# A change to a kernel

A Trainium2 kernel in Tile for eight cores. Each change is traced through the code before it is run; then its result is given, and at the end why.

## The inputs

From the reference program:

~~~python
D_MODEL = 1024
BATCH = 1
SEQ = 256
DEPTH = 2
DEC_BATCH = 1
DEC_SEQ = 2048
PAST_LEN = 256
GRID_W = 64
N_HEADS = 8
N_KV_HEADS = 2
HEAD_DIM = D_MODEL // 16
ATTN_W = N_HEADS * HEAD_DIM
KV_W = N_KV_HEADS * HEAD_DIM
CONV_W = D_MODEL // 4
POOL_W = D_MODEL // 4
POOL_WINDOWS = (2, 4, 8, 16)
POOL_GROUP = POOL_W // len(POOL_WINDOWS)
MIX_W = ATTN_W + CONV_W + POOL_W
SPLIT_SIZES = (ATTN_W, KV_W, KV_W, ATTN_W, CONV_W, CONV_W, CONV_W, CONV_W, POOL_W, POOL_W)
IN_W = sum(SPLIT_SIZES)
SPLIT_IDX = [int(i) for i in np.cumsum(SPLIT_SIZES)[:-1]]
CONV_K = 3
ROPE_THETA = 10000.0
Q_BLOCK = 128
EPS = 1e-6
kernel_name = "hybrid_dit_parallel_heads_step"
_drawn_inputs = setup_float32
def setup_float32(seed: int = 0) -> dict:
    key = jax.random.key(0)
    ks = jax.random.split(key, 20)
    f32 = jnp.float32
    nrm = lambda k, shape, s: jax.random.normal(k, shape, f32) * s
    return {
        "x_prompt": nrm(ks[0], (BATCH, SEQ, D_MODEL), 1.0),
        "x_sample": nrm(ks[1], (DEC_BATCH, DEC_SEQ, D_MODEL), 1.0),
        "cache_k": nrm(ks[2], (DEC_BATCH, DEPTH, PAST_LEN, N_KV_HEADS, HEAD_DIM), 1.0),
        "cache_v": nrm(ks[3], (DEC_BATCH, DEPTH, PAST_LEN, N_KV_HEADS, HEAD_DIM), 1.0),
        "c": nrm(ks[4], (DEC_BATCH, D_MODEL), 1.0),
        "c_ctx": nrm(ks[5], (D_MODEL,), 1.0),
        "norm_g": 1.0 + nrm(ks[6], (DEPTH, D_MODEL), 0.05),
        "w_ada": nrm(ks[7], (DEPTH, D_MODEL, 3 * D_MODEL), 0.5 * D_MODEL ** -0.5),
        "b_ada": nrm(ks[8], (DEPTH, 3 * D_MODEL), 0.02),
        "w_in": nrm(ks[9], (DEPTH, D_MODEL, IN_W), D_MODEL ** -0.5),
        "q_norm_g": 1.0 + nrm(ks[10], (DEPTH, HEAD_DIM), 0.05),
        "k_norm_g": 1.0 + nrm(ks[11], (DEPTH, HEAD_DIM), 0.05),
        "conv_w": nrm(ks[12], (DEPTH, CONV_K, CONV_W), CONV_K ** -0.5),
        "conv_b": nrm(ks[13], (DEPTH, CONV_W), 0.02),
        "pool_w": nrm(ks[14], (DEPTH, len(POOL_WINDOWS), POOL_GROUP, POOL_GROUP), POOL_GROUP ** -0.5),
        "pool_scale": 1.0 + nrm(ks[15], (DEPTH, POOL_W), 0.1),
        "w_out": nrm(ks[16], (DEPTH, MIX_W, D_MODEL), MIX_W ** -0.5),
        "final_g": 1.0 + nrm(ks[17], (D_MODEL,), 0.05),
    }
def setup_float32(seed=0):
    import zlib
    import numpy as np
    out = dict(_drawn_inputs(seed))
    spreads = {}
    factors = {'cache_k': 8.0, 'cache_v': 8.0, 'q_norm_g': 8.0, 'conv_b': 8.0, 'pool_scale': 4.511}
    for name, (base, spread) in spreads.items():
        noise = np.random.default_rng([zlib.crc32(name.encode()), seed]).standard_normal(out[name].shape)
        drawn = base * np.exp(spread * noise) if base else spread * noise
        out[name] = __import__('jax').numpy.asarray(drawn.astype(out[name].dtype))
    for name, factor in factors.items():
        out[name] = (out[name] * factor).astype(out[name].dtype)
    return out
def setup_inputs():
    return {k: jnp.asarray(v).astype(jnp.bfloat16) for k, v in setup_float32(0).items()}
~~~

## The kernel

This version passes the check below. Parts that the changes do not touch are left out, as marked.

~~~python
import numpy as np
import ml_dtypes
from concourse import mybir
import concourse.bass as bass
ACT = mybir.ActivationFunctionType
ALU = mybir.AluOpType
AX = mybir.AxisListType
BF = mybir.dt.bfloat16
F32 = mybir.dt.float32
NC = 8
TS, TP = 256, 32
T = TS + TP
SM, PR = slice(TP, T), slice(0, TP)
# ... lines 14 to 16 left out
GROUPS = [list(range(NC))]
# ... lines 18 to 34 left out
def _tables():
# ... lines 36 to 45 left out
    ic = np.zeros((NC, 128, 2, T), np.float32)
    for gi, win in enumerate((2, 4, 8, 16)):
        for nn, per, off in ((2048, TS, TP), (256, TP, 0)):
# ... lines 49 to 54 left out
    return cs, ic.reshape(NC * 128, 2 * T)
def kernel(tc, ins, outs):
# ... lines 57 to 62 left out
    def after(inst, dep, sync=False):
        kind = mybir.DependencyClass.Sync if sync else mybir.DependencyClass.NoSync
        tc.add_manual_dep(inst.ins, dep.ins.name, mybir.DependencyInfo(kind, mybir.DependencyReason.DATA),
                          reason="order")
    with (
# ... lines 68 to 70 left out
        tc.sbuf_pool(name="wk", bufs=2) as wk,
# ... lines 72 to 75 left out
    ):
        def psA(shape=(128, 2, 512), dt=F32):
            return pA.tile(list(shape), dt, name="psA", tag="A")
        def psM(shape=(128, 512), dt=F32):
            return pM.tile(list(shape), dt, name="psM", tag="M")
        def psV(shape=(128, 512), dt=F32):
            return pV.tile(list(shape), dt, name="psV", tag="V")
        def psP(shape=(128, 512), dt=F32):
            return pP.tile(list(shape), dt, name="psP", tag="P")
# ... lines 85 to 112 left out
        w_parts = {"kv": (512, 256), "q": (0, 512), "u": (2304, 256), "hc": (1280, 256), "cc": (1792, 256),
                   "za": (768, 512), "bc": (1536, 256), "zc": (2048, 256), "zp": (2560, 256)}
        w_place = {"u": ("wX", 0), "hc": ("wX", 256), "cc": ("wX", 512), "zp": ("wX", 768),
                   "za": ("wY", 0), "bc": ("wY", 512), "zc": ("wY", 768)}
        def load_w(l, W, big, names, gate=None):
            for nm in names:
# ... lines 119 to 129 left out
                if gate is not None:
                    after(d, gate, sync=True)
# ... lines 132 to 135 left out
        ps = psM((128, 512), BF)
# ... lines 137 to 142 left out
        nc.vector.tensor_scalar(ec[:], ec[:], 1.0, None, ALU.add)
# ... lines 144 to 148 left out
        nc.vector.tensor_tensor(csil[:, :, 1, :], s2v, csil[:, :, 0, :], ALU.subtract)
        cwh = pv[:, 22:42]
        def params():
            ps = psM((128, 512), BF)
# ... lines 153 to 157 left out
        def modulation(l, first=False):
            ps = psP()
# ... lines 160 to 164 left out
            if first:
# ... lines 166 to 168 left out
            nc.vector.tensor_tensor(ml[:], pj[:, :, 0, :],
                                    pv[:, 16 + 3 * l:19 + 3 * l].unsqueeze(2).to_broadcast([128, 3, 2]), ALU.add)
            last = nc.vector.tensor_tensor(ml[:], pj[:, :, 1, :], ml[:], ALU.add)
# ... lines 172 to 178 left out
            A = cst.tile([128, 8, 2], F32, name=f"A{l}")
            nc.vector.scalar_tensor_tensor(
                A[:], m24[:, 8:16, :], 1.0,
                pv[:, 8 * l:8 + 8 * l].unsqueeze(2).to_broadcast([128, 8, 2]), ALU.add, ALU.mult)
            return (A, m24[:, 0:8, :], m24[:, 16:24, :]), last
        m0, gate0 = modulation(0, first=True)
        mods = [m0]
        Ws, bigs = [{}, {}], [{}, {}]
        load_w(0, Ws[0], bigs[0], ["kv"])
        xT = cst.tile([128, 8, T], F32, name="xT")
        xps = []
        for hb in range(2):
            ps = psA((128, 4, 512), BF)
            for j in range(4):
                b = 4 * hb + j
                nc.tensor.transpose(ps[:, j, PR], xp[:, b * 128:(b + 1) * 128], ident[0:32, 0:32])
                for tb in range(2):
                    nc.tensor.transpose(ps[:, j, TP + tb * 128:TP + (tb + 1) * 128],
                                        xs[:, tb, b * 128:(b + 1) * 128], ident)
            nc.vector.tensor_copy(xT[:, 4 * hb:4 * hb + 4, :], ps[:, :, 0:T])
# ... lines 199 to 201 left out
        KP = [cst.tile([128, 8, TP], BF, name=f"KP_{l}") for l in range(2)]
        VP = [cst.tile([128, 8, TP], BF, name=f"VP_{l}") for l in range(2)]
        HG = [cst.tile([128, 10, 72], BF, name=f"HG_{l}") for l in range(2)]
        Q = [cst.tile([128, 4, TS], BF, name=f"Q{g}") for g in range(2)]
        QP = cst.tile([128, 4, TP], BF, name="QP")
        bdw = []
        def cache_loads(l, dep=None):
            kc = wk.tile([128, 2, 128], BF, name="kc")
# ... lines 210 to 215 left out
            for d in ds:
                if dep is not None:
                    after(d, dep, sync=True)
            return kc
        def cache_tiles(l, kc):
            ps = psP((128, 512), BF)
# ... lines 222 to 240 left out
        load_w(0, Ws[0], bigs[0], ["u", "hc", "cc", "za"], gate0)
        def score_limit():
            ps = psP((128, 4, 64))
# ... lines 244 to 248 left out
            nc.vector.tensor_scalar(lim[:], lim[:], 64.0, -SAFE, ALU.mult, ALU.add)
        lim = cst.tile([1, 2], F32, name="lim")
        def rstd(c0, c1, ps, sq_eng, src=None):
            n = c1 - c0
            for b in range(0, 8, 2):
                sq = wk.tile([128, 2, T], BF, name="sq")
                xv = xT[:, b:b + 2, c0:c1] if src is None else src[b // 4][:, b % 4:b % 4 + 2, c0:c1]
                if sq_eng is nc.scalar:
                    nc.scalar.activation(sq[:, :, 0:n], xv, ACT.Square)
                else:
                    sq_eng.tensor_tensor(sq[:, :, 0:n], xv, xv, ALU.mult)
                for j in range(2):
                    nc.tensor.matmul(ps[:, 0:n], lhsT=ones, rhs=sq[:, j, 0:n], start=(b + j == 0), stop=(b + j == 7))
            rs = wk.tile([128, T], F32, name="rs", bufs=1)
            nc.scalar.activation(rs[:, 0:n], ps[:, 0:n], ACT.Ln, scale=1.0 / 1024, bias=eps_t[:])
            nc.scalar.activation(rs[:, 0:n], rs[:, 0:n], ACT.Exp, scale=-0.5)
            return rs
        def silu(out, z, n):
            e = wk.tile([128, T], F32, name="esl")
# ... lines 268 to 271 left out
        CH = ((0, TP + 128), (TP + 128, T))
        class Layer:
            pass
        def make_layer(l):
            L = Layer()
            W = Ws[l]
            A, SH, GT = mods[l]
            st = {}
            def tiles():
                st["xn"] = lay.tile([128, 8, T], BF, name="xn")
                st["xlo"] = lay.tile([128, 8, TS], BF, name="xlo")
                st["mall"] = lay.tile([128, 2, 2, 4], BF, name="mall")
                st["VL"] = lay.tile([128, 2, 2, 65], BF, name="VL")
                st["KPl"] = lay.tile([128, 64], BF, name="KPl")
                nc.gpsimd.memset(st["VL"][:, :, :, 64:65], 1.0)
                st["KD"] = [[lay.tile([128, 128], BF, name=f"KD{g}{qb}") for g in range(2)] for qb in range(2)]
            def modulate(qb, rs, r0, xn_eng):
                xn = st["xn"]
                c0 = TP + qb * 128
                xm = wk.tile([128, 8, 128], F32, name="xm")
                for b in range(8):
                    nc.vector.scalar_tensor_tensor(xm[:, b], xT[:, b, c0:c0 + 128], A[:, b, 0:1],
                                                   rs[:, c0 - r0:c0 - r0 + 128], ALU.mult, ALU.mult)
                    if xn_eng is nc.scalar:
                        nc.scalar.activation(xn[:, b, c0:c0 + 128], xm[:, b], ACT.Identity, bias=SH[:, b, 0:1])
# ... lines 297 to 307 stand in the diff
                G.tensor_tensor(xq[:], xT[:, :, PR], rs[:, PR].unsqueeze(1).to_broadcast([128, 8, TP]), ALU.mult)
                G.tensor_tensor(xq[:], xq[:], A[:, :, 1:2].to_broadcast([128, 8, TP]), ALU.mult)
                G.tensor_tensor(st["xn"][:, :, PR], xq[:], SH[:, :, 1:2].to_broadcast([128, 8, TP]), ALU.add)
            def group_mm(out, lhs, rhs, first, start, stop):
                i = nc.tensor.matmul(out, lhsT=lhs, rhs=rhs, start=start, stop=stop, skip_group_check=True)
                if first is not None:
                    after(i, first)
                return i
            def headnorm(src, ss, n, gcol):
                sq = wk.tile([128, 512], BF, name="hsq")
                nc.scalar.activation(sq[:, 0:n], src, ACT.Square)
                nc.tensor.matmul(ss, lhsT=blk1, rhs=sq[:, 0:n], start=True, stop=True)
                hr = wk.tile([128, 512], F32, name="hr")
                nc.scalar.activation(hr[:, 0:n], ss, ACT.Ln, scale=1.0 / 64, bias=eps_t[:])
                nc.scalar.activation(hr[:, 0:n], hr[:, 0:n], ACT.Exp, scale=-0.5)
                st["last_hn"] = nc.vector.scalar_tensor_tensor(hr[:, 0:n], src, gcol, hr[:, 0:n], ALU.mult, ALU.mult)
                return hr
            def rope(hn, m, qb):
                n = m * 128
                cv = cs[:, 0:1, qb * 128:(qb + 1) * 128].to_broadcast([128, m, 128])
                sv = cs[:, 1:2, qb * 128:(qb + 1) * 128].to_broadcast([128, m, 128])
                sh = wk.tile([128, 4, 128], F32, name="sh", bufs=1)
                nc.vector.stream_shuffle(sh[:, 0:m, :].rearrange("p m t -> p (m t)"), hn[:, 0:n], SWAP)
                t1 = wk.tile([128, 4, 128], F32, name="t1")
                nc.gpsimd.tensor_tensor(t1[:, 0:m, :], hn[:, 0:n].rearrange("p (m t) -> p m t", m=m), cv, ALU.mult)
                nc.vector.tensor_tensor(sh[:, 0:m, :], sh[:, 0:m, :], sv, ALU.mult)
                nc.vector.tensor_tensor(t1[:, 0:m, :], t1[:, 0:m, :], sh[:, 0:m, :], ALU.add)
                return t1
            gk, gq = pv[:, 52 + l:53 + l], pv[:, 50 + l:51 + l]
            def kv(qb, bank):
                xn, VL, KD = st["xn"], st["VL"], st["KD"][qb]
                s0 = TP + qb * 128
                pk, pvv = bank(), bank()
                for k in range(8):
                    nc.tensor.matmul(pk[:, 0:128], lhsT=W["kv"][:, k, 0:128], rhs=xn[:, k, s0:s0 + 128],
                                     start=(k == 0), stop=(k == 7))
                for k in range(8):
                    nc.tensor.matmul(pvv[:, 0:128], lhsT=xn[:, k, s0:s0 + 128], rhs=W["kv"][:, k, 128:256],
                                     start=(k == 0), stop=(k == 7))
                nc.vector.tensor_copy(VL[:, qb, :, 0:64], pvv[:, 0:128].rearrange("p (g d) -> p g d", g=2))
                hn = headnorm(pk[:, 0:128], pk[:, 128:256], 128, gk)
                t1 = rope(hn, 1, qb)
                for g in range(2):
                    nc.scalar.copy(KD[g][64:128, :], t1[g * 64:g * 64 + 64, 0, :])
                    last = nc.vector.tensor_copy(KD[g][0:64, :], t1[g * 64:g * 64 + 64, 0, :])
                    nc.gpsimd.memset(KD[g][64:65, :], -1.0)
                return last
            def kv_prompt(bank):
                xn, KPl = st["xn"], st["KPl"]
                pk, pvp = bank(), bank()
                for k in range(8):
                    nc.tensor.matmul(pk[:, 0:TP], lhsT=W["kv"][:, k, 0:128], rhs=xn[:, k, PR],
                                     start=(k == 0), stop=(k == 7))
                for k in range(8):
                    nc.tensor.matmul(pvp[:, 0:TP], lhsT=W["kv"][:, k, 128:256], rhs=xn[:, k, PR],
                                     start=(k == 0), stop=(k == 7))
                nc.vector.tensor_copy(KPl[:, 32:64], pvp[:, 0:TP])
                hn = headnorm(pk[:, 0:TP], pk[:, 128:128 + TP], TP, gk)
                nc.vector.tensor_copy(KPl[:, 0:32], hn[:, 0:TP])
# ... lines 367 to 374 left out
            def exchange(halves):
                pairs = []
                for qb in halves:
                    r8 = slice(8 * qb, 8 * qb + 8)
                    for g in range(2):
                        pairs.append((KT[l][g][:, r8, :], st["KD"][qb][g][:]))
                    pairs.append((VA[l][:, r8, :, :].rearrange("p r g e -> p r (g e)"),
                                  st["VL"][:, qb].rearrange("p g e -> p (g e)")))
                send(pairs)
            def query(qb, bank):
                xn, xlo = st["xn"], st["xlo"]
                q0 = qb * 128
                pq, ss = bank(), bank()
                first = None
                for s in range(4):
                    for k in range(8):
                        i = group_mm(pq[:, s * 128:(s + 1) * 128], W["q"][:, k, s * 128:(s + 1) * 128],
                                     xn[:, k, TP + q0:TP + q0 + 128], first, first is None, False)
                        first = first or i
                    for k in range(8):
                        group_mm(pq[:, s * 128:(s + 1) * 128], W["q"][:, k, s * 128:(s + 1) * 128],
                                 xlo[:, k, q0:q0 + 128], first, False, k == 7)
                hn = headnorm(pq[:], ss[:], 512, gq)
                st["hn_inst"] = st["last_hn"]
                t1 = rope(hn, 4, qb)
                for g in range(2):
                    for par in range(2):
                        f = slice(64 * par, 64 * par + 64)
                        hi, lo = Q[g][0:64, par::2, q0:q0 + 128], Q[g][64:128, par::2, q0:q0 + 128]
                        nc.scalar.copy(hi, t1[f, 2 * g:2 * g + 2, :])
                        nc.vector.tensor_tensor(lo, t1[f, 2 * g:2 * g + 2, :], hi, ALU.subtract)
            def query_prompt(bank):
                xn = st["xn"]
                pq = bank()
                for s in range(4):
                    for k in range(8):
                        nc.tensor.matmul(pq[:, s * TP:(s + 1) * TP], lhsT=W["q"][:, k, s * 128:(s + 1) * 128],
                                         rhs=xn[:, k, PR], start=(k == 0), stop=(k == 7))
                hn = headnorm(pq[:, 0:128], pq[:, 128:256], 128, gq)
                hv = hn[:, 0:128].rearrange("p (s t) -> p s t", s=4)
                for g in range(2):
                    for par in range(2):
                        nc.gpsimd.tensor_copy(QP[64 * g:64 * g + 64, par::2, :],
                                              hv[64 * par:64 * par + 64, 2 * g:2 * g + 2, :])
            def set_max(qb, g, mb, bank):
# ... lines 420 to 423 left out
                nc.scalar.copy(Q[g][64:65, :, qb * 128:(qb + 1) * 128],
                                      mr[64:65, :].rearrange("p (h q) -> p h q", h=4))
            def cache_max(qb, bank, mbank, wide):
                mall = st["mall"]
                kk = [KT[l][g][0:64, 16:18, :].rearrange("p b k -> p (b k)") for g in range(2)]
                for g in range(2):
                    for h0 in ((0,) if wide else (0, 2)):
                        sp = bank()
                        nh = 4 if wide else 2
                        for h in range(h0, h0 + nh):
                            o = sp[:, h // 2, (h % 2) * 256:(h % 2) * 256 + 256] if wide else                                 sp[:, (h % 2) * 256:(h % 2) * 256 + 256]
                            nc.tensor.matmul(o, lhsT=Q[g][0:64, h, qb * 128:(qb + 1) * 128], rhs=kk[g],
                                             start=True, stop=True)
                        src = sp[:].rearrange("p a (b k) -> p (a b) k", b=2) if wide else                             sp[:].rearrange("p (b k) -> p b k", b=2)
                        nc.vector.tensor_reduce(mall[:, qb, g, h0:h0 + nh], src, AX.X, ALU.max)
                    set_max(qb, g, mall[:, qb, g, :], mbank)
            def check(bank):
                mn = lay.tile([128, 1], BF, name="mn")
                nc.vector.tensor_reduce(mn[:], st["mall"][:].rearrange("p a g h -> p (a g h)"), AX.X, ALU.min)
                pf = bank()
                nc.tensor.matmul(pf[0:1, 0:128], lhsT=mn[:], rhs=ident, start=True, stop=True)
                mf = lay.tile([1, 1], F32, name="mf")
                nc.vector.tensor_reduce(mf[:], pf[0:1, 0:128], AX.X, ALU.min)
                flag = lay.tile([1, 1], mybir.dt.int32, name="flag")
                nc.vector.tensor_tensor(flag[:], mf[:], lim[:, l:l + 1], ALU.is_lt)
                st["flag"] = flag
            def fallback():
                fv = nc.values_load(st["flag"][:], min_val=0, max_val=1)
                with tc.If(fv > 0):
                    for qb in range(2):
                        for g in range(2):
                            mp = wk.tile([128, 4, 3], F32, name="mp", bufs=1)
                            for h in range(4):
                                for ci, (b0, n) in enumerate(((0, 8), (8, 8), (16, 2))):
                                    sp = psA()
                                    for s in range((n + 3) // 4):
                                        m = min(4, n - 4 * s)
                                        nc.tensor.matmul(
                                            sp[:, s, 0:m * 128], lhsT=Q[g][0:64, h, qb * 128:(qb + 1) * 128],
                                            rhs=KT[l][g][0:64, b0 + 4 * s:b0 + 4 * s + m, :].rearrange(
                                                "p b k -> p (b k)"), start=True, stop=True)
                                    nc.vector.tensor_reduce(mp[:, h, ci:ci + 1], sp[:] if n == 8 else sp[:, 0, 0:256],
                                                            AX.XY if n == 8 else AX.X, ALU.max)
# ... lines 467 to 472 stand in the diff
                    nc.tensor.matmul(out, lhsT=W[w][:, k, b * 128:(b + 1) * 128], rhs=xn[:, k, c0:c1],
                                     start=(k == 0), stop=(k == 7))
            def halo_tiles():
                st["ue"] = lay.tile([128, 2, 320], BF, name="ue")
                st["ce"] = lay.tile([128, 2, 292], BF, name="ce")
                st["hsb"] = lay.tile([128, 2, T], BF, name="hsb")
            def uhc(c0, c1):
                ue, ce, hsb = st["ue"], st["ce"], st["hsb"]
                s0 = max(c0, TP)
                for b in range(2):
                    pu = psM()
                    proj(pu[:, 0:c1 - c0], "u", b, c0, c1)
                    nc.scalar.copy(ue[:, b, 8 + s0 - TP:8 + c1 - TP], pu[:, s0 - c0:c1 - c0])
                    if c0 == 0:
                        nc.scalar.copy(ue[:, b, 280:312], pu[:, PR])
                for b in range(2):
                    ph = psM()
                    proj(ph[:, 0:c1 - c0], "hc", b, c0, c1)
                    nc.scalar.copy(hsb[:, b, c0:c1], ph[:, 0:c1 - c0])
                    pc = psM()
                    proj(pc[:, 0:c1 - c0], "cc", b, c0, c1)
                    nc.vector.tensor_tensor(ce[:, b, 1 + s0 - TP:1 + c1 - TP], pc[:, s0 - c0:c1 - c0],
                                            hsb[:, b, s0:c1], ALU.mult)
                    if c0 == 0:
                        nc.vector.tensor_tensor(ce[:, b, 259:291], pc[:, PR], hsb[:, b, PR], ALU.mult)
            def halos():
                ue, ce = st["ue"], st["ce"]
                HL = lay.tile([128, 4, 18], BF, name="HL")
                for kind, (uc, cc_) in enumerate(((8, 1), (256, 256), (280, 259), (304, 290))):
                    nc.gpsimd.tensor_copy(HL[:, kind, 0:16].rearrange("p (b e) -> p b e", b=2), ue[:, :, uc:uc + 8])
                    nc.gpsimd.tensor_copy(HL[:, kind, 16:18].rearrange("p (b e) -> p b e", b=2),
                                          ce[:, :, cc_:cc_ + 1])
                send([(HG[l][:, 1:9, :], HL[:].rearrange("p k e -> p (k e)")),
                      (KP[l][:], st["KPl"][:, 0:32]), (VP[l][:], st["KPl"][:, 32:64])])
            def gate_tile(w, nb):
                st["s" + w] = lay.tile([128, nb, T], BF, name="s" + w)
            def gate(w, nb, c0, c1):
                for b in range(nb):
                    pz = psM()
                    proj(pz[:, 0:c1 - c0], w, b, c0, c1)
# ... lines 513 to 530 stand in the diff
                    pt = wk.tile([128, 2, 512], BF, name="pt", bufs=4)
                    nc.scalar.activation(pt[:], s_ps[:], ACT.Exp, scale=0.125)
# ... lines 533 to 542 stand in the diff
                nc.vector.tensor_tensor(on[:], po[:, :, 0:64], rl[:].unsqueeze(2).to_broadcast([128, 4, 64]),
                                        ALU.mult)
# ... lines 545 to 550 stand in the diff
                    srcv = HG[l][:, bass.ds(pid + slot, 1), kind * 18:(kind + 1) * 18]
                    nc.vector.tensor_copy(ue[:, :, ucol:ucol + 8],
                                          srcv[:, 0, 0:16].rearrange("p (b e) -> p b e", b=2))
                    nc.vector.tensor_copy(ce[:, :, ccol:ccol + 1],
                                          srcv[:, 0, 16:18].rearrange("p (b e) -> p b e", b=2))
                cv = lay.tile([128, 2, 290], BF, name="cv")
                for b in range(2):
                    w = [cwh[:, l * 6 + k * 2 + b:l * 6 + k * 2 + b + 1] for k in range(3)]
                    cb = cwh[:, 12 + l * 2 + b:13 + l * 2 + b]
                    nc.vector.tensor_scalar(cv[:, b, :], ce[:, b, 1:291], w[1], cb, ALU.mult, ALU.add)
                    nc.vector.scalar_tensor_tensor(cv[:, b, :], ce[:, b, 0:290], w[0], cv[:, b, :], ALU.mult, ALU.add)
                    nc.vector.scalar_tensor_tensor(cv[:, b, :], ce[:, b, 2:292], w[2], cv[:, b, :], ALU.mult, ALU.add)
                    pb = psM()
                    proj(pb[:, 0:T], "bc", b, 0, T)
                    for lo, hi, clo in ((TP, T, 0), (0, TP, 258)):
                        tb_ = wk.tile([128, TS], BF, name="cvb")
                        n = hi - lo
                        nc.vector.tensor_tensor(tb_[:, 0:n], pb[:, lo:hi], cv[:, b, clo:clo + n], ALU.mult)
                        nc.gpsimd.tensor_tensor(mix[:, 4 + b, lo:hi], tb_[:, 0:n], szc[:, b, lo:hi], ALU.mult)
            def pool():
                ue, mix, szp = st["ue"], st["mix"], st["szp"]
                dd = lay.tile([128, 2, T], BF, name="dd")
# ... lines 573 to 575 left out
                G.tensor_tensor(sA[:, :, 0:319], ue[:, :, 0:319], ue[:, :, 1:320], ALU.add)
                G.tensor_tensor(sB[:, :, 0:317], sA[:, :, 0:317], sA[:, :, 2:319], ALU.add)
                wsum = lay.tile([128, 2, T], F32, name="wsum")
                def put(p0, b, src, half):
                    for lo, n, c0 in ((TP, TS, 8), (0, TP, 280)):
# ... lines 581 to 584 left out
                G.tensor_tensor(sA[:, 1, 0:313], sB[:, 1, 0:313], sB[:, 1, 4:317], ALU.add)
                put(0, 1, sA, 4)
                G.tensor_tensor(sB[:, 1, 0:305], sA[:, 1, 0:305], sA[:, 1, 8:313], ALU.add)
                put(64, 1, sB, 8)
                for lo, n, c0 in ((TP, TS, 8), (0, TP, 280)):
                    G.tensor_tensor(dd[:, :, lo:lo + n], wsum[:, :, lo:lo + n], ue[:, :, c0:c0 + n], ALU.subtract)
                for b in range(2):
                    pp = psM()
                    nc.tensor.matmul(pp[:, 0:T], lhsT=bdw[l][:, b, :], rhs=dd[:, b, :], start=True, stop=True)
                    nc.vector.scalar_tensor_tensor(mix[:, 6 + b, :], pp[:, 0:T],
                                                   cwh[:, 16 + l * 2 + b:17 + l * 2 + b], szp[:, b, :],
                                                   ALU.mult, ALU.mult)
            def prompt():
                mix, sza = st["mix"], st["sza"]
                kvps = psP((128, 4, 128), BF)
# ... lines 600 to 607 left out
                for g in range(2):
                    r = slice(64 * g, 64 * g + 64)
                    sp = psP((128, 256))
                    nc.tensor.matmul(sp[:], lhsT=QP[r, :, :].rearrange("p h q -> p (h q)"), rhs=KP[l][r, :, :],
                                     start=True, stop=True)
                    nm = wk.tile([128, 1], F32, name="nm")
                    nc.vector.tensor_reduce(nm[:], sp[:], AX.X, ALU.max)
                    nc.vector.tensor_scalar(nm[:], nm[:], -0.125, None, ALU.mult)
                    pp_ = wk.tile([128, 256], BF, name="ppr")
                    lsum = wk.tile([128, 1], F32, name="lsum")
                    nc.scalar.activation(pp_[:], sp[:], ACT.Exp, scale=0.125, bias=nm[:], accum_out=lsum[:])
                    tp = psP((128, 2, 128), BF)
                    for b in range(2):
                        nc.tensor.transpose(tp[:, b, :], pp_[:, b * 128:(b + 1) * 128], ident)
                    pts = wk.tile([128, 2, 128], BF, name="pts")
                    nc.vector.tensor_copy(pts[:], tp[:])
                    op = psP((128, 64))
# ... lines 625 to 627 left out
                    rl = wk.tile([128, 1], F32, name="rlp")
                    nc.vector.reciprocal(rl[:], lsum[:])
                    o2 = wk.tile([128, 128], BF, name="o2")
# ... lines 631 to 635 left out
                    oc = psP((128, 64))
                    nc.tensor.matmul(oc[:], lhsT=o2[:], rhs=sel, start=True, stop=True)
                    nc.vector.tensor_tensor(mix[:, 2 * g:2 * g + 2, PR], oc[:].rearrange("p (b q) -> p b q", b=2),
                                            sza[:, 2 * g:2 * g + 2, PR], ALU.mult)
            def outproj_a():
                mix = st["mix"]
                c0, c1 = CH[0]
                for b in range(8):
                    py = psM()
                    for k in range(8):
                        nc.tensor.matmul(py[:, c0:c1], lhsT=W["out"][:, k, b * 128:(b + 1) * 128],
                                         rhs=mix[:, k, c0:c1], start=(k == 0), stop=(k == 7))
                    nc.vector.scalar_tensor_tensor(xT[:, b, TP:c1], py[:, TP:c1], GT[:, b, 0:1], xT[:, b, TP:c1],
                                                   ALU.mult, ALU.add)
                    nc.vector.scalar_tensor_tensor(xT[:, b, PR], py[:, PR], GT[:, b, 1:2], xT[:, b, PR],
                                                   ALU.mult, ALU.add)
            def outproj_b(banks):
                mix = st["mix"]
                c0, c1 = CH[1]
                firsts = [None, None]
                ks = (0, 1, 4, 5, 6, 7, 2, 3)
                for part in (ks[:6], ks[6:]):
                    for b in range(8):
                        for k in part:
                            o = banks[b // 4][:, (b % 4) * 128:(b % 4) * 128 + 128]
                            i = group_mm(o, W["out"][:, k, b * 128:(b + 1) * 128], mix[:, k, c0:c1], firsts[b // 4],
                                         firsts[b // 4] is None, k == 3)
                            firsts[b // 4] = firsts[b // 4] or i
                for b in range(8):
# ... lines 665 to 671 stand in the diff
            c0, c1 = CH[tb]
            s0 = max(c0, TP)
            rs = rstd(c0, c1, bank(), sq_eng)
            yT = lay.tile([128, 8, 128], BF, name="yT", tag="xn")
            yTp = lay.tile([128, 8, TP], BF, name="yTp")
            for b in range(8):
                nc.vector.scalar_tensor_tensor(yT[:, b, :], xT[:, b, s0:c1], pv[:, 42 + b:43 + b],
                                               rs[:, s0 - c0:c1 - c0], ALU.mult, ALU.mult)
                if tb == 0:
                    nc.vector.scalar_tensor_tensor(yTp[:, b, :], xT[:, b, PR], pv[:, 42 + b:43 + b], rs[:, PR],
                                                   ALU.mult, ALU.mult)
            ps = bank((128, 8, 128), BF)
            for b in range(8):
                nc.tensor.transpose(ps[:, b, :], yT[:, b, :], ident)
            yt = lay.tile([128, 1280 if tb == 0 else 1024], BF, name=f"yt{tb}", tag=("sA", "sB")[tb])
            nc.vector.tensor_copy(yt[:, 0:1024], ps[:].rearrange("p b c -> p (b c)"))
            yg = wts.tile([128, 8, 1024], BF, name=f"yg{tb}", tag=("wX", "wY")[tb])
            dsts, srcs = [yg[:]], [yt[:, 0:1024]]
            if tb == 0:
# ... lines 691 to 695 left out
                ygp = lay.tile([128, 8, 256], BF, name="ygp", tag="xlo")
# ... lines 697 to 702 left out
                    inc += cc.remote_dma_broadcast_einops(d, s, remote_sem=recv, repeat="R p f -> S p R f")
                cc.wait_inc(recv, inc, acquire=dsts)
            nc.sync.dma_start(out=o_ys[0].rearrange("(r b p) d -> b p r d", r=8, b=2)[tb], in_=yg[:])
            if tb == 0:
                dst = o_yp[0].rearrange("(r t) (hb b c) -> b t r hb c", r=8, hb=2, b=4)
                for b in range(4):
                    for hb in range(2):
                        nc.sync.dma_start(out=dst[b][:, :, hb, :],
                                          in_=ygp[b * 32:(b + 1) * 32, :, hb * 128:(hb + 1) * 128])
        def two(t):
            it = iter((t[:, 0, :], t[:, 1, :]))
            return lambda: next(it)
        L0 = make_layer(0)
        L0.tiles()
        rs0 = rstd(0, T, psV(), nc.scalar, xps)
        xmA = L0.modulate(0, rs0, 0, nc.scalar)
        L0.kv(0, two(psA()))
# ... lines 720 to 735 stand in the diff
        ic = cst.tile([128, 2, T], F32, name="ic")
        gated(ic[:], ic_d[bass.ds(pid * 128, 128), :].rearrange("p (a t) -> p a t", a=2), gq0)
        pool_weights(0, gq0)
        wada.append(wts.tile([128, 8, 384], BF, name="wada", tag="wada"))
        gated(wada[1][:], ins["w_ada"][1].rearrange("(k p) c -> p k c", p=128), gq0)
# ... lines 741 to 759 stand in the diff
        L0.conv()
        L0.gate("zp", 2, 0, T)
        L0.pool()
        L0.prompt()
        m1, _ = modulation(1)
# ... lines 765 to 818 stand in the diff
~~~

## The check

Each version is built for the chip and then run in the instruction-level simulator with its race detector on. The run must end, and the outputs must be finite and agree with the reference within bounds. A version can fail by a data race, a semaphore race, a deadlock, NaN or inf, wrong values, a read of memory that it has not written, or a refusal by the build. The simulator fills memory that was never written with NaN and refuses most reads of bytes that still belong to an earlier tile. Tile gives a tile its slot at its first write; tiles of one tag take their slots in the order in which the code first writes them, while other ready work may be reordered; a deadlock over slots is found when the kernel is built. The race detector takes semaphore waits and drains, with what follows from them, as order. Queue order serves between TensorE's matmuls and transposes, except in the row-tile case below; on another engine it does not order a compute instruction's write after an earlier compute instruction's read, whatever the distance. It also counts as data races, when nothing orders them, two engines on one PSUM bank and 32-partition quadrant, reads included; two matmuls from different row tiles of one tiling mode into one bank and quadrant; and two Pool instructions in which different Q7 cores both read or both write the same 16 partitions, the cores being counted from each operand's start partition. A wait on an engine's compute instruction covers its earlier compute instructions. Most reads of SBUF or PSUM bytes last written under another tensor's name are refused, padding included.

## Change 1, to the kernel above

~~~diff
--- before.py
+++ after.py
@@ -297,11 +297,15 @@
                     else:
                         xn_eng.tensor_scalar(xn[:, b, c0:c0 + 128], xm[:, b], SH[:, b, 0:1], None, ALU.add)
                 return xm
-            def low_part(qb, xm):
+            def low_part(qb, xm, share):
                 c0 = TP + qb * 128
                 for b in range(8):
-                    nc.vector.scalar_tensor_tensor(st["xlo"][:, b, qb * 128:qb * 128 + 128], xm[:, b], SH[:, b, 0:1],
-                                                   st["xn"][:, b, c0:c0 + 128], ALU.add, ALU.subtract)
+                    xl, xh = st["xlo"][:, b, qb * 128:qb * 128 + 128], st["xn"][:, b, c0:c0 + 128]
+                    if share and b >= 5:
+                        nc.gpsimd.tensor_tensor(xm[:, b], xm[:, b], xh, ALU.subtract)
+                        nc.gpsimd.tensor_scalar(xl, xm[:, b], SH[:, b, 0:1], None, ALU.add)
+                    else:
+                        nc.vector.scalar_tensor_tensor(xl, xm[:, b], SH[:, b, 0:1], xh, ALU.add, ALU.subtract)
             def modulate_prompt(rs):
                 xq = wk.tile([128, 8, TP], F32, name="xq", bufs=1)
                 G = nc.gpsimd
@@ -467,6 +471,8 @@
                             mb = wk.tile([128, 4], BF, name="mb", bufs=1)
                             nc.vector.tensor_reduce(mb[:], mp[:], AX.X, ALU.max)
                             set_max(qb, g, mb, psM)
+                    for g in range(2):
+                        unit(0, g)
             def proj(out, w, b, c0, c1):
                 xn = st["xn"]
                 for k in range(8):
@@ -513,18 +519,14 @@
                     silu(st["s" + w][:, b, c0:c1], pz[:, 0:c1 - c0], c1 - c0)
             def mix_tile():
                 st["mix"] = lay.tile([128, 8, T], BF, name="mix")
-            def unit(qb, g, between=None):
-                mix = st["mix"]
-                qs = slice(qb * 128, (qb + 1) * 128)
-                ms = slice(TP + qb * 128, TP + (qb + 1) * 128)
+            def unit_part(qb, g, blocks):
                 vb = psV()
                 po = vb[:, 0:260].rearrange("p (h e) -> p h e", h=4)
-                ot = vb[:, 320:448].bitcast(BF).rearrange("p (b q) -> p b q", b=2)
+                qs = slice(qb * 128, (qb + 1) * 128)
                 first = None
-                order = [16, 17] + list(range(16))
-                for jp in range(9):
+                for jp in range(0, len(blocks), 2):
                     s_ps = psA()
-                    js = order[2 * jp:2 * jp + 2]
+                    js = blocks[jp:jp + 2]
                     for s, j in enumerate(js):
                         nc.tensor.matmul(s_ps[:, s, :], lhsT=KT[l][g][:, j, :], rhs=Q[g][:, :, qs],
                                          start=True, stop=True)
@@ -533,10 +535,21 @@
                     for s, j in enumerate(js):
                         for h in range(4):
                             i = group_mm(po[:, h, :], pt[:, s, h * 128:(h + 1) * 128], VA[l][:, j, g, :], first,
-                                         first is None, jp == 8 and s == 1)
+                                         first is None, j == blocks[-1])
                             first = first or i
-                if between is not None:
-                    between()
+                return vb
+            def unit_save(vb):
+                sv = wk.tile([128, 260], F32, name="sv")
+                nc.vector.tensor_copy(sv[:], vb[:, 0:260])
+                return sv
+            def unit_finish(qb, g, vb, sv=None):
+                mix = st["mix"]
+                ms = slice(TP + qb * 128, TP + (qb + 1) * 128)
+                po = vb[:, 0:260].rearrange("p (h e) -> p h e", h=4)
+                ot = vb[:, 320:448].bitcast(BF).rearrange("p (b q) -> p b q", b=2)
+                if sv is not None:
+                    nc.vector.tensor_tensor(sv[:], sv[:], vb[:, 0:260], ALU.add)
+                    po = sv[:].rearrange("p (h e) -> p h e", h=4)
                 rl = wk.tile([128, 4], F32, name="rl")
                 nc.vector.reciprocal(rl[:], po[:, :, 64])
                 on = wk.tile([128, 4, 64], BF, name="on")
@@ -545,6 +558,9 @@
                 for b in range(2):
                     nc.tensor.transpose(ot[:, b, :], on[:, 2 * b:2 * b + 2, :].rearrange("p h d -> p (h d)"), ident)
                 nc.vector.tensor_tensor(mix[:, 2 * g:2 * g + 2, ms], ot, st["sza"][:, 2 * g:2 * g + 2, ms], ALU.mult)
+            KEYS = [16, 17] + list(range(16))
+            def unit(qb, g):
+                unit_finish(qb, g, unit_part(qb, g, KEYS))
             def conv():
                 ue, ce, mix, szc = st["ue"], st["ce"], st["mix"], st["szc"]
                 for slot, kind, ucol, ccol in ((0, 1, 0, 0), (2, 0, 264, 257), (0, 3, 272, 258), (2, 2, 312, 291)):
@@ -665,7 +681,7 @@
                     nc.vector.scalar_tensor_tensor(xT[:, b, c0:c1], banks[b // 4][:, (b % 4) * 128:(b % 4) * 128 + 128],
                                                    GT[:, b, 0:1], xT[:, b, c0:c1], ALU.mult, ALU.add)
             for k_, f in list(locals().items()):
-                if callable(f) or k_ == "st":
+                if callable(f) or k_ in ("st", "KEYS"):
                     setattr(L, k_, f)
             return L
         def final(tb, bank, sq_eng):
@@ -720,16 +736,14 @@
         xmB = L0.modulate(1, rs0, 0, nc.scalar)
         L0.kv(1, two(psA()))
         L0.exchange((0, 1))
-        L0.low_part(0, xmA)
-        L0.low_part(1, xmB)
+        L0.low_part(0, xmA, True)
         cache_tiles(0, kc0)
         L0.query(0, two(psA()))
         gq0 = L0.st["hn_inst"]
-        L0.query(1, two(psA()))
-        L0.cache_max(0, psA, psV, True)
-        L0.cache_max(1, psA, psV, True)
+        L0.cache_max(0, psA, psP, True)
+        L0.low_part(1, xmB, True)
+        L0.modulate_prompt(rs0)
         score_limit()
-        L0.check(psV)
         load_w(0, Ws[0], bigs[0], ["zc", "bc", "zp"], gq0)
         def gated(out, in_, dep):
             after(nc.sync.dma_start(out=out, in_=in_), dep, sync=True)
@@ -741,19 +755,26 @@
         load_w(0, Ws[0], bigs[0], ["out"], gq0)
         kc1 = cache_loads(1, gq0)
         pool_weights(1, gq0)
-        L0.modulate_prompt(rs0)
-        L0.kv_prompt(psM)
+        L0.mix_tile()
+        v00 = L0.unit_part(0, 0, L0.KEYS)
+        L0.query(1, psM)
+        L0.cache_max(1, psM, psP, False)
+        L0.check(psP)
+        L0.gate_tile("za", 4)
+        L0.gate("za", 4, *CH[0])
+        L0.unit_finish(0, 0, v00)
+        L0.unit(0, 1)
+        L0.kv_prompt(psP)
         L0.halo_tiles()
         L0.uhc(0, T)
         L0.halos()
-        L0.gate_tile("za", 4)
-        L0.gate("za", 4, 0, T)
         L0.query_prompt(psP)
         L0.fallback()
         load_w(1, Ws[1], bigs[1], ["kv", "q", "u", "hc", "cc", "za", "bc", "zc", "zp"])
-        L0.mix_tile()
-        L0.unit(0, 0)
-        L0.unit(0, 1)
+        v10 = L0.unit_part(1, 0, L0.KEYS)
+        L0.gate("za", 4, *CH[1])
+        L0.unit_finish(1, 0, v10)
+        L0.unit(1, 1)
         L0.gate_tile("zc", 2)
         L0.gate_tile("zp", 2)
         L0.gate("zc", 2, 0, T)
@@ -765,54 +786,51 @@
         mods.append(m1)
         cache_tiles(1, kc1)
         L1 = make_layer(1)
-        L0.unit(1, 0)
-        L0.unit(1, 1)
         L0.outproj_a()
         L1.tiles()
         rs1 = rstd(*CH[0], psM(), nc.gpsimd)
         xmA = L1.modulate(0, rs1, 0, nc.gpsimd)
         L1.kv(0, psM)
         L1.exchange((0,))
-        L1.low_part(0, xmA)
+        L1.low_part(0, xmA, False)
+        L1.modulate_prompt(rs1)
         L1.query(0, psM)
-        L1.cache_max(0, psM, psM, False)
-        L1.modulate_prompt(rs1)
-        ob = psA()
-        L0.outproj_b((ob[:, 0, :], ob[:, 1, :]))
-        rs2 = rstd(*CH[1], psV(), nc.scalar)
+        L1.cache_max(0, psM, psP, False)
+        L0.outproj_b((psM(), psM()))
+        rs2 = rstd(*CH[1], psP(), nc.scalar)
         xmB = L1.modulate(1, rs2, CH[1][0], nc.scalar)
-        L1.kv(1, two(psA()))
+        L1.gate_tile("za", 4)
+        L1.gate("za", 4, *CH[0])
+        L1.kv(1, psM)
+        gk1 = L1.st["last_hn"]
         L1.exchange((1,))
-        L1.low_part(1, xmB)
-        L1.query(1, two(psA()))
+        L1.mix_tile()
+        sv = [L1.unit_save(L1.unit_part(0, g, L1.KEYS[0:10])) for g in range(2)]
+        L1.low_part(1, xmB, True)
+        for g in range(2):
+            L1.unit_finish(0, g, L1.unit_part(0, g, L1.KEYS[10:18]), sv[g])
+        L1.query(1, psM)
         gq1 = L1.st["hn_inst"]
-        L1.cache_max(1, psA, psV, True)
-        L1.check(psV)
+        L1.cache_max(1, psM, psP, False)
+        L1.check(psP)
         load_w(1, Ws[1], bigs[1], ["out"], gq1)
         L1.halo_tiles()
-        L1.kv_prompt(psM)
-        L1.uhc(*CH[0])
-        L1.gate_tile("za", 4)
-        L1.gate("za", 4, *CH[0])
-        L1.uhc(*CH[1])
+        L1.kv_prompt(psP)
+        L1.uhc(0, T)
         L1.halos()
+        L1.query_prompt(psP)
         L1.gate("za", 4, *CH[1])
+        L1.fallback()
+        L1.unit(1, 0)
         L1.gate_tile("zc", 2)
+        L1.gate_tile("zp", 2)
         L1.gate("zc", 2, 0, T)
-        L1.query_prompt(psP)
-        L1.fallback()
-        L1.mix_tile()
-        L1.unit(0, 0)
-        L1.unit(0, 1)
         L1.conv()
-        L1.gate_tile("zp", 2)
         L1.gate("zp", 2, 0, T)
         L1.pool()
         L1.prompt()
-        L1.unit(1, 0)
-        L1.unit(1, 1)
         L1.outproj_a()
         final(0, psM, nc.gpsimd)
-        ob = psA()
-        L1.outproj_b((ob[:, 0, :], ob[:, 1, :]))
-        final(1, psV, nc.scalar)
+        L1.unit(1, 1)
+        L1.outproj_b((psM(), psM()))
+        final(1, psP, nc.scalar)
~~~

### Trace

**Step 1. The hunks, in order.**
- `low_part` gains `share`; blocks 5 to 7 go to Pool, `xm` in place, then `xlo`.
- `fallback` ends with `unit(0, g)` inside the `If`: tags V, A, `pt`, `rl`, `on`, and tile `mix`.
- `unit` splits into `unit_part`, `unit_save` (new tag `sv` in `wk`) and `unit_finish`; `KEYS` becomes a layer attribute.
- L0: `query(1)` and its maxima move to psM and psP, `unit_part(0, 0)` starts before them, `gate("za")` splits, `kv_prompt` takes psP, and units of half 1 move ahead of `outproj_a`.
- L1: `outproj_b` takes two psM tiles, half 0 runs in two key ranges, and `unit(1, 1)` follows `final(0)`.

**Step 2. Pool operands in `low_part`.** `nc.gpsimd.tensor_tensor(xm[:, b], xm[:, b], xh, ALU.subtract)` takes float32 and bf16 from SBUF, all from partition 0. Mixed inputs already appear in `dd`, where `wsum` is F32 and `ue` is BF. The next line reads `xm[:, b]` and the `[128,1]` pointer `SH[:, b, 0:1]`, the form used in `modulate`. The Trainium skill's GPSIMD page warns that consecutive Pool instructions are no barrier between cores. Here core k reads only the 16 partitions it wrote, and the dependency is one between tile accesses, for which Tile issues the wait. Values: (xm − xh) + SH against (xm + SH) − xh differs only by float32 rounding, small beside the bf16 low part.

**Step 3. Does anyone still need the old `xm`?** It is overwritten for b = 5, 6, 7. Its other reader is the activation that forms `xn`, and `xh` is that same `xn` block, so the Pool subtract must wait for it anyway. With `xn_eng` on gpsimd (L1, half 0) the call passes `share` False. `xm` has two slots: xmA and xmB of L0 are both finished before L1 writes its own. Closed.

**Step 4. Key ranges.** KEYS = [16, 17, 0..15]. For the full list, `range(0, 18, 2)` gives 9 trips: jp = 0 → 16, 17; jp = 8 → 6, 7; jp = 16 → 14, 15. `stop` is set where `j == blocks[-1]`, that is j = 15, as before. `KEYS[0:10]` = 16, 17, 0..7, 5 trips, last j = 7. `KEYS[10:18]` = 8..15, 4 trips. Their union is all 18 blocks, none twice. Blocks 0 to 7 are `r8` of half 0 and 8 to 15 of half 1; both exchanges precede both ranges in the code. The sums add, because both ranges use the same row 64 of Q as the shift: no `set_max(0, ...)` falls between them.

**Step 5. PSUM bits in the split unit.** The first matmul of a range has start=True, and `after(i, first)` holds the others behind it. By the Trainium skill's PSUM page that clear covers the whole bank, so the other heads find clear bits and overwrite, then accumulate. The four heads fill 4 × 65 = 260 columns, exactly what `unit_save` copies; nothing unwritten is read. The transposes into columns 320:448 clear bits but not data, and they need `on`, which is made from finished sums.

**Step 6. `sv` slots and operands.** `wk` has bufs=2 and two `sv` tiles are live together: sv[0], sv[1]. No third is ever made, since `unit` passes none. `tensor_tensor(sv[:], sv[:], vb[:, 0:260], ALU.add)` has one PSUM input, the allowed number. Then `on` multiplies two SBUF inputs, both from partition 0. 39-43 unchanged in place

**Step 7. Could a V slot block?** v00 is held through `query(1, psM)`, `cache_max(1, psM, psP, False)`, `check(psP)` and a gate on psM. None takes psV. v10 is held over one gate on psM. In L1 each vb is saved before the next is first written. One slot would already do.

**Step 8. Tags M and P.** `query(1, psM)` and `kv(1, psM)` hold two M tiles, as `L1.query(0, psM)` did in the passing version, so at least two slots exist. `outproj_b((psM(), psM()))` holds two and requests no third until its own reads finish. What of `kv_prompt(psP)`, with `pk` and `pvp` both from P? The pool's bufs are left out, so one slot is assumed. Then pvp's first matmul waits for pk's release, which needs Square, the `ss` matmul into pk[:, 128:160], Ln and the product into `hr`. None of these reads pvp, and ready work may go past the waiting matmul, so no cycle arises. `set_max` lines 420 to 423 are left out; nothing printed shows how many banks it takes.

**Step 9. The `If`.** `unit(0, g)` writes `st["mix"]` and reads `st["sza"]`, both in columns 32:160. In L0, `mix_tile()` and `gate("za", 4, *CH[0])` precede `fallback`; CH[0] is (0, 160). In L1 both precede as well. `unit` is defined later in `make_layer` but is called after it is bound. No V tile is live at either `fallback`. If the flag is set, half 0 is redone with the full maxima; half 1 units come after. Could an early `unit_part` before the check give inf where the flag is set? Scores against `cache_k`, scaled by 8, have spread about 500 and row maxima well above 800, while fresh keys of norm about 64 meet queries of the same size only if `k_norm_g` were scaled as well. It is not: fresh keys have norm near 8, so fresh scores stay near 512 at most. The printed inputs do not suggest an overflow.

**Step 10. Readers that moved.** `query(0)` reads `xlo` 0:128 after `low_part(0)`, and `query(1)` follows `low_part(1)` in both layers. Gate za CH[0] reads the prompt columns of `xn`: `modulate_prompt` precedes it in both layers, and in L1 it uses rs1 before rs2 takes the single `rs` slot. `unit_finish(1, 0, v10)` follows gate CH[1]. Q is shared by layers: every L0 unit now stands before `L1.query(0)`. Each `check` follows both `cache_max` calls.

**Step 11. Slots of `lay` and the weights.** L1 `mix` is first written in `unit_finish`, after `L0.outproj_b` read the old one. L1 `sza` is written after L0's units and `prompt`. In `final(0)`, yT takes the `xn` tag, and yg0 takes `wX`: the last `xn` and `zp` reads were in `gate("zp")`. `L1.unit(1, 1)` after `final(0)` reads only Q, KT, VA, `sza` and `mix`, and writes `mix` columns 160:288, which `outproj_a` (0:160) did not need. The remote handshake lines are left out; sends keep their order.

**Step 12. Names.** `k_ in ("st", "KEYS")` puts the list on the layer, and `locals()` holds it although `unit` closes over it. `gk1` is unused. Every call of `low_part` passes three arguments.

**Step 13. Weighing.** No printed line leads to a fault. The riskiest new access is the added `vb` of the second key range, closed by `first is None` as its start flag together with the `sv` add. What remains is space for `sv` and the unseen pool sizes. The forecast is a pass.

Verdict before the run: it passes the check (chance of passing: 77 in 100).

### Result

The version passed the check.

## Why change 1 passed

A near version read memory that it had not written, or went out of bounds:

~~~text
concourse.bass_interp.WorkerFailure: Worker process crashed during simulation: 1 (exit code 1), 3 (exit code 1), 4 (exit code 1), 5 (exit code 1), 6 (exit code 1), 7 (exit code 1), 8 (exit code 1)
Worker 1 raised RuntimeError: Attempt to read data for sbuf tensor xn_268 (id: 45) accessed memory that's partially uninitialized
(The other workers' errors are in this exception's `raised`, and on stderr.)
~~~

From that version to this one:

~~~diff
--- before.py
+++ after.py
@@ -743,4 +743,5 @@
         L0.cache_max(0, psA, psP, True)
         L0.low_part(1, xmB, True)
+        L0.modulate_prompt(rs0)
         score_limit()
         load_w(0, Ws[0], bigs[0], ["zc", "bc", "zp"], gq0)
@@ -764,5 +765,4 @@
         L0.unit_finish(0, 0, v00)
         L0.unit(0, 1)
-        L0.modulate_prompt(rs0)
         L0.kv_prompt(psP)
         L0.halo_tiles()
@@ -794,4 +794,5 @@
         L1.exchange((0,))
         L1.low_part(0, xmA, False)
+        L1.modulate_prompt(rs1)
         L1.query(0, psM)
         L1.cache_max(0, psM, psP, False)
@@ -815,5 +816,4 @@
         load_w(1, Ws[1], bigs[1], ["out"], gq1)
         L1.halo_tiles()
-        L1.modulate_prompt(rs1)
         L1.kv_prompt(psP)
         L1.uhc(0, T)
~~~

The easiest place to break is the early `L0.gate("za", 4, *CH[0])`. `CH[0]` is (0, 160), so `proj` takes `rhs=xn[:, k, c0:c1]` over `xn` columns 0:160. Each layer's `modulate` calls write only columns 32:160 and 160:288. Columns 0:32 come only from `st["xn"][:, :, PR]` in `modulate_prompt`.

In this version `L0.modulate_prompt(rs0)` follows `L0.low_part(1, xmB, True)`, and `L1.modulate_prompt(rs1)` precedes `L1.query(0, psM)`. Both therefore stand ahead of their layer's first za gate, and Tile makes the matmuls wait for the Pool writes.

The near version kept the two calls after the gates, just before each `kv_prompt`. Its message says `xn_268` is "partially uninitialized", which fits columns 0:32 unwritten. The message does not name the reading instruction or the layer. It is likely the L0 gate, the first reader of those columns in the code.

The rule is the check's refusal to read unwritten memory. Tile can order a read only after a write that the code has already issued. In L1 the move also puts the use of `rs1` ahead of `rs2` in code order, which share the one slot of `rs` (`bufs=1`). What that alone would have done is not run.

On a chip. No chip run of this version is shown, and a pass in the simulator leaves that open.

The trace in hindsight. The forecast was right. Step 10 decided it: "`modulate_prompt` precedes it in both layers" is the line that the near version lacked. Step 13 nevertheless ranked the second range's `vb` as riskiest.

Step 1 is false in "units of half 1 move ahead of `outproj_a`": in L0 they already stood directly before `L0.outproj_a()`, and they moved ahead of the zc gate and `conv`. Step 7 is false in "In L1 each vb is saved": `unit_save` takes two, those of `KEYS[0:10]`; the `KEYS[10:18]` pair goes straight to `unit_finish`. Step 11 is false where it lists `mix` among what `L1.unit(1, 1)` reads: `unit_finish` only writes `mix`, and the transposes also read `ident`.

Steps 8 and 11 rested on unseen pool sizes, `set_max` lines and handshake lines. The pass settles the open slot doubts of step 8 and the space doubt of step 13.

To carry over. When a projection over a column range is moved earlier, list who writes each part of that range, prompt columns included, and check that every such writer stands before it in the code of each layer.
